# A change to a kernel

A Trainium2 kernel in raw Bass. Each change is traced through the code before it is run; then its result is given, and at the end why.

## The inputs

From the reference program:

~~~python
D_MODEL = 1024
BATCH = 1
SEQ = 256
DEPTH = 2
N_MIXERS = 2
N_RG_LAYERS = (DEPTH + 1) // 2
N_AT_LAYERS = DEPTH // 2
NORM_EPS = 1e-6
LRU_WIDTH = D_MODEL
LRU_N_BLOCKS = 4
LRU_BLOCK_W = LRU_WIDTH // LRU_N_BLOCKS
CONV_WIDTH = 4
LRU_C = 8.0
A_MIN, A_MAX = 0.9, 0.999
ATT_WIDTH = D_MODEL
N_HEADS = 8
HEAD_DIM = ATT_WIDTH // N_HEADS
ROT_DIM = HEAD_DIM // 4
ROPE_THETA = 500000.0
MOBA_BLOCK = 256
MOBA_TOPK = 3
Q_CHUNK = 16
kernel_name = "hybrid_rglru_moba_gated"
_drawn_inputs = setup_inputs
def setup_inputs(seed: int = 0) -> dict:
    key = jax.random.key(seed)
    ks = jax.random.split(key, 20)
    na, nb = N_RG_LAYERS, N_AT_LAYERS
    f32 = jnp.float32
    def nrm(k, shape, fan_in):
        return jax.random.normal(k, shape, f32) * (fan_in ** -0.5)
    a_c = jax.random.uniform(ks[9], (na, LRU_WIDTH), f32, A_MIN, A_MAX)
    a0 = a_c ** (1.0 / LRU_C)
    lam = jnp.log(a0) - jnp.log1p(-a0)
    return {
        "x": jax.random.normal(ks[0], (BATCH, SEQ, D_MODEL), f32),
        "rg_norm": 1.0 + 0.02 * jax.random.normal(ks[1], (na, D_MODEL), f32),
        "rg_w_in": nrm(ks[2], (na, D_MODEL, 2 * LRU_WIDTH), D_MODEL),
        "rg_conv_w": nrm(ks[3], (na, CONV_WIDTH, LRU_WIDTH), CONV_WIDTH),
        "rg_conv_b": 0.01 * jax.random.normal(ks[4], (na, LRU_WIDTH), f32),
        "rg_w_rgate": nrm(ks[5], (na, LRU_N_BLOCKS, LRU_BLOCK_W, LRU_BLOCK_W), LRU_BLOCK_W),
        "rg_b_rgate": 0.01 * jax.random.normal(ks[6], (na, LRU_N_BLOCKS, LRU_BLOCK_W), f32),
        "rg_w_igate": nrm(ks[7], (na, LRU_N_BLOCKS, LRU_BLOCK_W, LRU_BLOCK_W), LRU_BLOCK_W),
        "rg_b_igate": 0.01 * jax.random.normal(ks[8], (na, LRU_N_BLOCKS, LRU_BLOCK_W), f32),
        "rg_lambda": lam,
        "rg_w_out": nrm(ks[10], (na, LRU_WIDTH, D_MODEL), LRU_WIDTH),
        "at_norm": 1.0 + 0.02 * jax.random.normal(ks[11], (nb, D_MODEL), f32),
        "at_w_in": nrm(ks[12], (nb, D_MODEL, 4 * ATT_WIDTH), D_MODEL),
        "at_w_out": nrm(ks[13], (nb, ATT_WIDTH, D_MODEL), ATT_WIDTH),
        "final_norm": 1.0 + 0.02 * jax.random.normal(ks[14], (D_MODEL,), f32),
    }
def setup_inputs(seed=0):
    import zlib
    import numpy as np
    out = dict(_drawn_inputs(seed))
    spreads = {}
    factors = {'rg_norm': 6.063,
     'rg_b_rgate': 8.0,
     'rg_b_igate': 8.0,
     'at_norm': 8.0,
     'final_norm': 2.879}
    for name, (base, spread) in spreads.items():
        noise = np.random.default_rng([zlib.crc32(name.encode()), seed]).standard_normal(out[name].shape)
        drawn = base * np.exp(spread * noise) if base else spread * noise
        out[name] = __import__('jax').numpy.asarray(drawn.astype(out[name].dtype))
    for name, factor in factors.items():
        out[name] = (out[name] * factor).astype(out[name].dtype)
    return out
~~~

## The kernel

This version passes the check below. Parts that the changes do not touch are left out, as marked.

~~~python
from contextlib import ExitStack
import numpy as np
import concourse.bass as bass
from concourse import mybir
from concourse.alu_op_type import AluOpType as ALU
D = 1024
T = 256
P = 128
KT = D // P
WARM = 14
NPIECE = 4
TT = T // P
NR = 4
CW = D // NR
HT = CW // P
TAPS = 4
# ... lines 17 to 21 left out
NCONST = TAPS + 4
CHUNK = KT * CW
GCHUNK = HT * 2 * CW
S_XQ, S_GK, S_RV, S_OG, S_O2 = range(5)
NSLOT = 5
# ... lines 27 to 29 left out
def build(nc, x_t, w_xq, w_gk, w_ri, w_v, w_og, w_o2, consts, gains, rope, ident_mask, out_t):
    ctx = ExitStack()
    with ctx:
        def sb(name, cols, dt=F32):
            return ctx.enter_context(nc.sbuf_tensor(name, [P, cols], dt))
        def sem(name):
            return ctx.enter_context(nc.semaphore(name))
        raw = [sb(f"raw{j}", CHUNK) for j in range(NSLOT)]
        whi = [sb(f"whi{j}", CHUNK, F32R) for j in range(NSLOT)]
        wlo = [sb(f"wlo{j}", CHUNK, F32R) for j in range(NSLOT)]
        xt = sb("xt", KT * T)
        hhi, hlo = sb("hhi", KT * T, F32R), sb("hlo", KT * T, F32R)
        sq = sb("sq", KT * T)
        con = sb("con", NR * HT * NCONST)
# ... lines 44 to 46 left out
        ones = sb("ones", P)
        ssum = sb("ssum", T)
        xn, gs = sb("xn", HT * T), sb("gs", HT * T)
        zeros = sb("zeros", 2 * T, BF16)
        warm = sb("warm", 1)
        eps, minus1 = sb("eps", 1), sb("minus1", NR * HT)
        half_b = sb("half_b", NR * HT * 2)
        lam = sb("lam", 6 * NR * HT)
        c4 = sb("c4", NR * HT * 2)
# ... lines 56 to 62 stand in the diff
        tr, ti, tg = sb("tr", HT * T), sb("ti", HT * T), sb("tg", HT * T)
        av, a2 = sb("av", HT * T), sb("a2", HT * T)
        mv, ix = sb("mv", HT * T), sb("ix", HT * T)
        uu, hh = sb("uu", HT * T), sb("hh", HT * T)
        sg, yy = sb("sg", HT * T), sb("yy", HT * T)
        yhi, ylo = sb("yhi", HT * T, F32R), sb("ylo", HT * T, F32R)
        qk = sb("qk", TT * 4 * P)
        rt, vv = mv, ix
        qT, kT = tr, ti
        pr = sb("pr", HT * 3 * P)
        pT = sb("pT", HT * 3 * P)
# ... lines 74 to 76 left out
        W = [psum(f"work{i}") for i in range(4)]
        A = [psum(f"acc{i}") for i in range(4)]
        def v3(t, n, m, at=0):
            return t[:, at:at + n * m].rearrange("p (n m) -> p n m", n=n)
        def f(t):
            return t.bitcast(F32)
        g_rg, g_at, g_fin = (gn[:, i * KT:(i + 1) * KT] for i in range(3))
        cos_t, sin_t = (rp[:, i * TT * HALF:(i + 1) * TT * HALF] for i in range(2))
        ident, mask = idm[:, 0:P], idm[:, P:2 * P]
        raw_in = [sem(f"raw_in{j}") for j in range(NSLOT)]
        x_in = [sem(f"x_in{c}") for c in range(NPIECE)]
        w0_in = [sem(f"w0_in{c}") for c in range(2)]
        hi_rdy = [sem(f"hi_rdy{j}") for j in range(NSLOT)]
# ... lines 90 to 102 stand in the diff
             "pT_v o_done out_w out_rdy").split())
        block = ctx.enter_context(nc.Block())
        @block.sync
        def _(sp):
            def load(j, n, dram, at, words=CHUNK, first=False):
                if not first:
                    sp.wait_ge(hi_rdy[j], n)
                    sp.wait_ge(lo_rdy[j], n)
                sp.dma_start(raw[j][:, 0:words],
                             dram[bass.ds(at, 1), :, :].rearrange("a p c -> p (a c)")).then_inc(raw_in[j], 16)
# ... lines 113 to 124 left out
            load(S_OG, 0, w_og, 0, first=True)
            load(S_O2, 0, w_o2, 0, first=True)
# ... lines 127 to 132 stand in the diff
                if r > 1:
# ... lines 134 to 155 stand in the diff
            sp.wait_ge(out_w, 4 * 16)
        @block.gpsimd
        def _(pool):
            pool.memset(zeros[:, :], 0.0).then_inc(const_rdy, 1)
            pool.memset(ones[:, :], 1.0).then_inc(const_rdy, 1)
            pool.memset(eps[:, :], EPS).then_inc(const_rdy, 1)
            pool.memset(minus1[:, :], -1.0).then_inc(const_rdy, 1)
            ts, tt = pool.tensor_scalar, pool.tensor_tensor
# ... lines 164 to 178 left out
            def log_sigmoid():
# ... lines 180 to 191 left out
                chain(tt(L[4], L[4], L[5], ALU.add))
                c43 = v3(c4, L8, 2)
# ... lines 194 to 200 stand in the diff
                        pool.wait_ge(ss_done, n)
# ... lines 202 to 208 stand in the diff
                return pe.matmul(o, w, x, start=start, stop=stop, skip_group_check=True)
            def split3(o, ahi, alo, bhi, blo, start, stop):
                mm(o, ahi, bhi, start=start)
                mm(o, ahi, blo)
                return mm(o, alo, bhi, stop=stop)
# ... lines 214 to 225 stand in the diff
                    if wait_h:
                        pe.wait_ge(h_hi, (wait_h - 1) * KT + k + 1)
                        pe.wait_ge(h_lo, (wait_h - 1) * KT + k + 1)
                    for m in range(HT):
                        w = slice(k * CW + m * P, k * CW + m * P + P)
                        h = slice(k * T, (k + 1) * T)
# ... lines 232 to 242 stand in the diff
                    for t in range(TT):
                        w = slice(k * CW, (k + 1) * CW)
                        h = slice(k * T + t * P, k * T + t * P + P)
                        last = split3(bank[:, t * CW:(t + 1) * CW], hhi[:, h], hlo[:, h], whi[j][:, w], wlo[j][:, w],
                                      k == 0 and t == 0, k == KT - 1)
                last.then_inc(used[j], 1)
            def clear_acc():
# ... lines 250 to 260 stand in the diff
                        last = split3(A[c // 2][:, (c % 2) * T:(c % 2 + 1) * T], whi[j][:, w], wlo[j][:, w],
                                      y_hi[:, y], y_lo[:, y], False, last_of_layer and k == HT - 1)
                    if last_of_layer and c % 2 == 1 and c < KT - 1:
                        last.then_inc(out_done, 1)
                last.then_inc(used[j], 1)
            def sum_squares(n, bank):
                pe.wait_ge(ssum_step, (n + 1) * (KT - 1))
                for t in range(TT):
                    last = mm(bank[:, t:t + 1], ssum[:, t * P:(t + 1) * P], ones[:, 0:1], start=t == 0, stop=True)
                last.then_inc(ss_done, 1)
            def sum_all_squares():
                for k in range(KT):
                    if k % 2 == 0:
                        pe.wait_ge(sq_rdy, 2 * NPIECE + k // 2 + 1)
                    for t in range(TT):
                        last = mm(W[1][:, t:t + 1], sq[:, k * T + t * P:k * T + (t + 1) * P], ones[:, 0:1],
                                  start=k == 0 and t == 0, stop=k == KT - 1)
                last.then_inc(ss_done, 1)
            def broadcast_rms(n, bank):
                pe.wait_ge(diag_rdy, n + 1)
                mm(bank[:, 0:T], ones[:, :], diag[:, :], start=True, stop=True).then_inc(rb_done, 1)
            pe.wait_ge(const_rdy, 1)
            for i in range(WARM):
                mm(W[3][:, :], zeros[:, 0:P], zeros[:, :], start=True, stop=True)
            def gates(r, first=False):
                chunk_ready(S_RV, r)
                pe.wait_ge(xchi_rdy, r + 1)
                pe.wait_ge(xclo_rdy, r + 1)
                if first:
                    pe.wait_ge(rb_rdy, 1)
                else:
                    pe.wait_ge(tr_rdy, r)
                    pe.wait_ge(ti_rdy, r)
                for g in range(2):
                    for m in range(HT):
                        for k in range(HT):
                            w = slice(k * 2 * CW + g * CW + m * P, k * 2 * CW + g * CW + m * P + P)
                            x = slice(k * T, (k + 1) * T)
                            last = split3(W[2 + g][:, m * T:(m + 1) * T], whi[S_RV][:, w], wlo[S_RV][:, w],
                                          xchi[:, x], xclo[:, x], m == 0 and k == 0, k == HT - 1)
                    last.then_inc(used[S_RV] if g else r_done, 1)
            def next_branch(r):
                pe.wait_ge(xn_rdy, r)
                project(S_XQ, r, W[0])
            def this_gate(r):
# ... lines 306 to 312 stand in the diff
            pe.wait_ge(xn_rdy, 2)
            clear_acc()
            with pe.Fori(1, NR - 1) as r:
                next_branch(r + 1)
# ... lines 317 to 324 stand in the diff
                pe.wait_ge(pT_a, r + 1)
                pe.wait_ge(pT_v, r + 1)
                for h in range(HT):
                    mm(W[1][:, h * T:(h + 1) * T], vv[:, h * P:(h + 1) * P], pT[:, h * 3 * P:h * 3 * P + T], start=True)
# ... lines 329 to 355 stand in the diff
                    pe.wait_ge(rb_rdy, 2)
                else:
                    pe.wait_ge(y_rdy, r + NR)
                for b, g0 in ((0, 0), (1, 2)):
                    for h in range(HT):
                        for t in range(TT):
                            last = pe.transpose(W[b][:, h * T + t * P:h * T + (t + 1) * P],
# ... lines 363 to 390 stand in the diff
        @block.scalar
        def _(act):
            def split_hi(j, n, words=CHUNK, slot_free=False):
                act.wait_ge(raw_in[j], 16 * n if j == S_XQ else 16 * n + 16)
                if not slot_free:
                    act.wait_ge(used[j], n)
                nc.scalar.activation(whi[j][:, 0:words], raw[j][:, 0:words], ACT.Copy).then_inc(hi_rdy[j], 1)
# ... lines 398 to 440 left out
            def keep_rms(n, bank):
                act.wait_ge(rb_done, n + 1)
                nc.scalar.activation(rinv[:, :], bank[:, 0:T], ACT.Copy).then_inc(rb_rdy, 1)
# ... lines 444 to 470 stand in the diff
            nc.scalar.activation(warm[:, :], eps[:, :], ACT.Exp)
            def round1(r, first=False, last=False):
                def gate_tanh():
                    act.wait_ge(gn_rdy, r + 1)
                    if not first:
                        act.wait_ge(sg_rdy, r)
                    nc.scalar.activation(tg[:, :], gs[:, :], ACT.Tanh, scale=0.5).then_inc(tg_rdy, 1)
# ... lines 478 to 487 stand in the diff
                    if g == 1 and not first:
                        act.wait_ge(ix_rdy, r)
                    for m in range(HT):
                        ins = nc.scalar.activation(t[:, m * T:(m + 1) * T], W[2 + g][:, m * T:(m + 1) * T], ACT.Tanh,
                                                   bias=cb_a[:, m * 2 + g:m * 2 + g + 1], scale=0.5)
# ... lines 493 to 497 left out
                for i, (dst, rdy) in enumerate(((a2, a2_rdy), (av, a_rdy))):
                    for m in range(HT):
# ... lines 500 to 521 stand in the diff
                if last:
                    split_hi(S_GK, r + 1)
# ... lines 524 to 536 left out
            def token_scaled(dst, bank, rdy):
                for t in range(TT):
# ... lines 539 to 562 stand in the diff
                token_scaled(lambda t: vv[:, t * CW:(t + 1) * CW], W[3], v_rdy)
                act.wait_ge(t_done, r + 1)
                if not first:
# ... lines 566 to 573 stand in the diff
                        act.wait_ge(pT_done, 2 * r)
                        act.wait_ge(rc_rdy, 2 * r)
                    for t in range(TT):
                        s = slice(0, P) if t == 0 else slice(P, 3 * P)
# ... lines 578 to 595 stand in the diff
            rms(2, W[1])
        @block.vector
        def _(dve):
            tt, stt, ts = nc.vector.tensor_tensor, nc.vector.scalar_tensor_tensor, nc.vector.tensor_scalar
            def split_lo(j, n, words=CHUNK):
                dve.wait_ge(hi_rdy[j], n + 1)
                tt(wlo[j][:, 0:words], raw[j][:, 0:words], f(whi[j])[:, 0:words], ALU.subtract)\
                    .then_inc(lo_rdy[j], 1)
# ... lines 604 to 617 left out
            def inverse_rms(n):
# ... lines 619 to 623 left out
                for t in range(TT):
                    ins = ts(diag[:, t * P:(t + 1) * P], ident, rtok[:, TT + t:TT + t + 1], None, ALU.mult)
# ... lines 626 to 635 left out
            dve.sem_inc(lo_rdy[S_XQ], 1)
            def normalise(dst, bank):
# ... lines 638 to 651 stand in the diff
                    for m in range(HT):
                        dve.wait_ge(xc_init, HT * r + m + 1)
# ... lines 654 to 659 left out
            def conv_low(r):
                dve.wait_ge(xchi_rdy, r + 1)
                tt(xclo[:, :], xc[:, :], f(xchi)[:, :], ALU.subtract).then_inc(xclo_rdy, 1)
# ... lines 663 to 666 left out
            conv_low(0)
            split_lo(S_GK, 1)
# ... lines 669 to 697 stand in the diff
                dve.wait_ge(u_rdy, r + 1)
                dve.wait_ge(a_rdy, HT * (r + 1))
                for m in range(HT):
                    s = slice(m * T, (m + 1) * T)
                    nc.vector.tensor_tensor_scan(hh[:, s], av[:, s], uu[:, s], 0.0, ALU.mult, ALU.add)\
                        .then_inc(scan_rdy, 1)
# ... lines 704 to 711 stand in the diff
                if last:
                    split_lo(S_GK, r + 1)
# ... lines 714 to 724 left out
            for c in range(5):
                if c < 4:
                    residual(c, 0)
                if c > 0:
                    for k in (2 * c - 2, 2 * c - 1):
# ... lines 730 to 740 stand in the diff
            def table(t):
# ... lines 742 to 750 stand in the diff
                for i, (a, b) in enumerate(((x1v, cos_t), (x2v, sin_t), (x2v, cos_t), (x1v, sin_t))):
                    tt(rt5[:, i, :, :, :], a, table(b), ALU.mult).then_inc(rope_m, 1)
                dve.wait_ge(rope_m, 4 * r + 4)
                tt(x1v, rt5[:, 0, :, :, :], rt5[:, 1, :, :, :], ALU.subtract)
                tt(x2v, rt5[:, 2, :, :, :], rt5[:, 3, :, :, :], ALU.add).then_inc(rope_rdy, 1)
                if not first:
# ... lines 757 to 767 stand in the diff
                    tt(dia, dia, mask.rearrange("p (a m) -> p a m", a=1).to_broadcast([P, 2, P]), ALU.add)\
                        .then_inc(masked, 1)
                    dve.wait_ge(masked, 2 * r + h + 1)
                    nc.vector.reduce_max(mx[:, h * TT:h * TT + 1], W[b][:, 0:P], AX).then_inc(mx_rdy, 1)
                    nc.vector.reduce_max(mx[:, h * TT + 1:h * TT + 2], W[b][:, P:3 * P], AX).then_inc(mx_rdy, 1)
# ... lines 773 to 781 stand in the diff
                    dve.wait_ge(rc_rdy, 2 * r + h + 1)
# ... lines 783 to 797 stand in the diff
            dve.wait_ge(rb_done, 3)
            for k in range(KT):
                s = slice(k * T, (k + 1) * T)
                ins = stt(sq[:, s], xt[:, s], g_fin[:, k:k + 1], W[1][:, 0:T], ALU.mult, ALU.mult)
                if k % 2:
                    ins.then_inc(out_rdy, 1)
def kernel(x, rg_norm, rg_w_in, rg_conv_w, rg_conv_b, rg_w_rgate, rg_b_rgate, rg_w_igate, rg_b_igate, rg_lambda,
           rg_w_out, at_norm, at_w_in, at_w_out, final_norm):
    import concourse.bacc as bacc
    from concourse.bass_utils import run_bass_kernel_spmd
# ... lines 808 to 840 left out
    ins = [nc.dram_tensor(k, v.shape, mybir.dt.from_np(v.dtype), kind="ExternalInput").ap() for k, v in arrays.items()]
# ... lines 842 to 846 left out
~~~

## The check

Each version is built for the chip and then run in the instruction-level simulator with its race detector on. The run must end, and the outputs must be finite and agree with the reference within bounds. A version can fail by a data race, a semaphore race, a deadlock, NaN or inf, wrong values, a read of memory that it has not written, or a refusal by the build. The simulator fills memory that was never written with NaN and refuses most reads of bytes that still belong to an earlier tile.

## Change 1, to the kernel above

~~~diff
--- before.py
+++ after.py
@@ -56,7 +56,7 @@
         rinv = sb("rinv", T)
         rtok = sb("rtok", 2 * TT)
         diag = sb("diag", T)
-        con_v, con_a = sb("con_v", HT * NCONST), sb("con_a", HT * NCONST)
+        con_v = sb("con_v", HT * NCONST)
         cb_a = sb("cb_a", HT * 4)
         xc = sb("xc", CW * HT)
         xchi, xclo = sb("xchi", HT * T, F32R), sb("xclo", HT * T, F32R)
@@ -90,13 +90,13 @@
         lo_rdy = [sem(f"lo_rdy{j}") for j in range(NSLOT)]
         used = [sem(f"used{j}") for j in range(NSLOT)]
         (c_in, i_in, half_hi, half_lo, diag_rdy, rb_done, rb_rdy, const_rdy, sq_rdy, ss_done, std_rdy, h_hi, h_lo, c4_rdy, ssum_step, gn_rdy, xn_rdy, lam_abs, lam_step, hb_rdy, e_lam,
-         zero_done, con_v_rdy, con_a_rdy, cb_a_rdy, r_done, out_done, xc_init, conv_step, xchi_rdy,
+         zero_done, con_v_rdy, cb_a_rdy, r_done, out_done, xc_init, conv_step, xchi_rdy,
          xclo_rdy, tr_rdy, ti_rdy, tg_rdy, a_rdy, a2_rdy, a2c_rdy, m_rdy, ix_rdy, u_rdy, scan_rdy, sg_rdy, y_rdy,
          yhi_rdy, ylo_rdy, x1_rdy, rtok_rdy, q_rdy, k_rdy, v_rdy, rope_m, rope_rdy, t_done,
          qT_rdy, kT_rdy, s_done, masked, mx_rdy, nb_rdy, exp_rdy, rc_rdy, pr_rdy, pT_done, pT_a,
          pT_v, o_done, out_w, out_rdy) = (sem(n) for n in (
              "c_in i_in half_hi half_lo diag_rdy rb_done rb_rdy const_rdy sq_rdy ss_done std_rdy h_hi h_lo c4_rdy ssum_step gn_rdy xn_rdy lam_abs lam_step hb_rdy e_lam "
-             "zero_done con_v_rdy con_a_rdy cb_a_rdy r_done out_done xc_init conv_step xchi_rdy "
+             "zero_done con_v_rdy cb_a_rdy r_done out_done xc_init conv_step xchi_rdy "
              "xclo_rdy tr_rdy ti_rdy tg_rdy a_rdy a2_rdy a2c_rdy m_rdy ix_rdy u_rdy scan_rdy sg_rdy y_rdy "
              "yhi_rdy ylo_rdy x1_rdy rtok_rdy q_rdy k_rdy v_rdy rope_m rope_rdy t_done "
              "qT_rdy kT_rdy s_done masked mx_rdy nb_rdy exp_rdy rc_rdy pr_rdy pT_done pT_a "
@@ -127,6 +127,9 @@
             for r in range(1, NR):
                 if r == 1:
                     load(S_GK, r + 1, w_gk, r + 1)
+                elif r == 2:
+                    load(S_O2, 1, w_o2, 1)
+                    load(S_OG, 1, w_og, 1)
                 else:
                     load(S_OG, r - 1, w_og, r - 1)
                 load(S_XQ, r + 2, w_xq, r + 2)
@@ -134,22 +137,16 @@
                     load(S_GK, r + 1, w_gk, r + 1)
                 load(S_RV, r + 1, *((w_ri, r + 1, GCHUNK) if r < NR - 1 else (w_v, 0)))
             load(S_OG, NR - 1, w_og, NR - 1)
-            load(S_O2, 1, w_o2, 1)
-            load(S_GK, 5, w_gk, 5)
+            load(S_GK, NR + 1, w_gk, NR + 1)
             load(S_RV, NR + 1, w_v, 1)
-            load(S_OG, 4, w_og, 4)
-            for r in range(2, NR):
-                load(S_XQ, NR + r, w_xq, NR + r)
-                if r == 2:
-                    load(S_GK, NR + r, w_gk, NR + r)
-                    load(S_RV, NR + r, w_v, r)
-                    load(S_OG, NR + r - 1, w_og, NR + r - 1)
+            for r in range(1, NR):
+                load(S_OG, NR + r - 1, w_og, NR + r - 1)
+                if r > 1:
                     load(S_O2, r, w_o2, r)
-            load(S_GK, 7, w_gk, 7)
-            load(S_RV, NR + 3, w_v, 3)
-            load(S_OG, 6, w_og, 6)
-            load(S_O2, 3, w_o2, 3)
-            load(S_XQ, 8, w_xq, 8)
+                load(S_XQ, NR + 1 + r, w_xq, NR + 1 + r)
+                if r < NR - 1:
+                    load(S_GK, NR + 1 + r, w_gk, NR + 1 + r)
+                    load(S_RV, NR + 1 + r, w_v, 1 + r)
             for c in range(4):
                 sp.wait_ge(out_rdy, c + 1)
                 sp.dma_start(out_t[:, c * 2 * T:(c + 1) * 2 * T], sq[:, c * 2 * T:(c + 1) * 2 * T]).then_inc(out_w, 16)
@@ -194,7 +191,7 @@
                 ts(c43[:, :, 0], L[4], 4.0, None, ALU.mult).then_inc(c4_rdy, 1)
                 ts(c43[:, :, 1], L[4], 8.0, None, ALU.mult).then_inc(c4_rdy, 1)
             log_sigmoid()
-            for n in range(2):
+            def sum_tiles(n):
                 for k in range(1, KT):
                     pool.wait_ge(sq_rdy, n * NPIECE + k // 2 + 1)
                     if k == 1 and n:
@@ -202,7 +199,36 @@
                     if k > 1:
                         pool.wait_ge(ssum_step, n * (KT - 1) + k - 1)
                     a = sq[:, 0:T] if k == 1 else ssum[:, :]
-                    pool.tensor_tensor(ssum[:, :], a, sq[:, k * T:(k + 1) * T], ALU.add).then_inc(ssum_step, 1)
+                    tt(ssum[:, :], a, sq[:, k * T:(k + 1) * T], ALU.add).then_inc(ssum_step, 1)
+            def conv_start(r):
+                pool.wait_ge(con_v_rdy, r + 1)
+                pool.wait_ge(xn_rdy, r + 1)
+                for m in range(HT):
+                    c0 = m * NCONST
+                    ts(xc[:, m * T:(m + 1) * T], xn[:, m * T:(m + 1) * T], con_v[:, c0 + TAPS - 1:c0 + TAPS],
+                       con_v[:, c0 + TAPS:c0 + TAPS + 1], ALU.mult, ALU.add).then_inc(xc_init, 1)
+            def round1(r, first=False, last=False):
+                if not last:
+                    pool.wait_ge(ix_rdy, r + 1)
+                    conv_start(r + 1)
+                pool.wait_ge(tg_rdy, r + 1)
+                if not first:
+                    pool.wait_ge(y_rdy, r)
+                pool.scalar_tensor_tensor(sg[:, :], tg[:, :], 1.0, gs[:, :], ALU.add, ALU.mult).then_inc(sg_rdy, 1)
+                if not last:
+                    pool.wait_ge(hi_rdy[S_RV], r + 2)
+                    tt(wlo[S_RV][:, 0:GCHUNK], raw[S_RV][:, 0:GCHUNK], f(whi[S_RV])[:, 0:GCHUNK], ALU.subtract)\
+                        .then_inc(lo_rdy[S_RV], 1)
+                if first:
+                    pool.wait_ge(hi_rdy[S_O2], 1)
+                    tt(wlo[S_O2][:, :], raw[S_O2][:, :], f(whi[S_O2])[:, :], ALU.subtract).then_inc(lo_rdy[S_O2], 1)
+            sum_tiles(0)
+            conv_start(0)
+            round1(0, first=True)
+            with pool.Fori(1, NR - 1) as r:
+                round1(r)
+            round1(NR - 1, last=True)
+            sum_tiles(1)
         @block.tensor
         def _(pe):
             def mm(o, w, x, start=False, stop=False):
@@ -214,12 +240,12 @@
             def chunk_ready(j, n):
                 pe.wait_ge(hi_rdy[j], n + 1)
                 pe.wait_ge(lo_rdy[j], n + 1)
-            def project(j, n, bank, wait_h=0, between=None, at=KT // 2, halves=False):
+            def project(j, n, bank, wait_h=0, between={}, halves=False):
                 if not halves:
                     chunk_ready(j, n)
                 for k in range(KT):
-                    if between and k == at:
-                        between()
+                    if k in between:
+                        between[k]()
                     if halves and k % (KT // 2) == 0:
                         pe.wait_ge(half_hi, 2 * n + 2 * k // KT + 1)
                         pe.wait_ge(half_lo, 2 * n + 2 * k // KT + 1)
@@ -232,11 +258,11 @@
                         last = split3(bank[:, m * T:(m + 1) * T], whi[j][:, w], wlo[j][:, w], hhi[:, h], hlo[:, h],
                                       k == 0 and m == 0, k == KT - 1)
                 last.then_inc(used[j], 1)
-            def project_tok(j, n, bank, wait_h=0, between=None):
+            def project_tok(j, n, bank, wait_h=0, between={}):
                 chunk_ready(j, n)
                 for k in range(KT):
-                    if between and k == KT // 2:
-                        between()
+                    if k in between:
+                        between[k]()
                     if wait_h:
                         pe.wait_ge(h_hi, (wait_h - 1) * KT + k + 1)
                         pe.wait_ge(h_lo, (wait_h - 1) * KT + k + 1)
@@ -250,11 +276,13 @@
                 for a in A:
                     last = mm(a[:, :], zeros[:, 0:P], zeros[:, :], start=True)
                 last.then_inc(zero_done, 1)
-            def project_out(j, n, yn, last_of_layer=False, y_hi=yhi, y_lo=ylo):
+            def project_out(j, n, yn, last_of_layer=False, y_hi=yhi, y_lo=ylo, between={}):
                 chunk_ready(j, n)
                 pe.wait_ge(yhi_rdy, yn + 1)
                 pe.wait_ge(ylo_rdy, yn + 1)
                 for c in range(KT):
+                    if c in between:
+                        between[c]()
                     for k in range(HT):
                         w = slice(k * D + c * P, k * D + c * P + P)
                         y = slice(k * T, (k + 1) * T)
@@ -306,7 +334,7 @@
                 pe.wait_ge(gn_rdy, r)
                 project(S_GK, r, W[1])
             project(S_XQ, 0, W[0], wait_h=1, halves=True)
-            project(S_GK, 0, W[1], between=lambda: sum_squares(0, W[3]), at=5)
+            project(S_GK, 0, W[1], between={5: lambda: sum_squares(0, W[3])})
             broadcast_rms(0, W[3])
             project(S_XQ, 1, A[3], halves=True)
             gates(0, first=True)
@@ -317,8 +345,8 @@
                 this_gate(r)
                 gates(r)
                 project_out(S_OG, r - 1, r - 1)
+            gates(NR - 1)
             this_gate(NR - 1)
-            gates(NR - 1)
             project_out(S_OG, NR - 2, NR - 2)
             project_out(S_O2, 0, NR - 1, last_of_layer=True, y_hi=xchi, y_lo=xclo)
             def pv(r):
@@ -329,27 +357,21 @@
                     last = mm(W[1][:, h * T + P:(h + 1) * T], vv[:, CW + h * P:CW + (h + 1) * P],
                               pT[:, h * 3 * P + T:(h + 1) * 3 * P], stop=True)
                 last.then_inc(o_done, 1)
-            def round2(r, first=False):
+            def scores(r):
+                pe.wait_ge(qT_rdy, r + 1)
+                pe.wait_ge(kT_rdy, r + 1)
+                pe.wait_ge(v_rdy, r + 1)
+                for h, b in ((0, 3), (1, 0)):
+                    mm(W[b][:, 0:P], qT[:, h * T:h * T + P], kT[:, h * T:h * T + P], start=True, stop=True)
+                    mm(W[b][:, P:3 * P], qT[:, h * T + P:(h + 1) * T], kT[:, h * T:(h + 1) * T],
+                       start=True, stop=True).then_inc(s_done, 1)
+            def key(r):
+                pe.wait_ge(gn_rdy, r + NR)
+                project_tok(S_GK, r + NR, W[2])
+            def attend(r, first=False):
                 n = r + NR
                 if not first:
-                    pe.wait_ge(exp_rdy, 4 * r)
-                else:
-                    pe.wait_ge(xn_rdy, NR)
-                project_tok(S_XQ, n, W[0], wait_h=2 if first else 0)
-                if first:
-                    pe.wait_ge(gn_rdy, NR)
-                    sum_squares(1, W[1])
-                    pe.wait_ge(tr_rdy, NR)
-                    pe.wait_ge(ti_rdy, NR)
-                    project_tok(S_GK, n, W[2], between=lambda: broadcast_rms(1, W[1]))
-                    clear_acc()
-                else:
-                    pv(r - 1)
                     pe.wait_ge(pT_v, r)
-                    project_tok(S_GK, n, W[2])
-                if not first:
-                    pe.wait_ge(masked, 2 * r)
-                    pe.wait_ge(exp_rdy, 4 * r)
                 project_tok(S_RV, n, W[3])
                 pe.wait_ge(rope_rdy, r + 1)
                 if first:
@@ -363,28 +385,35 @@
                                                 qk[:, (t * 4 + g0 + h) * P:(t * 4 + g0 + h + 1) * P], ident)
                 last.then_inc(t_done, 1)
                 pe.wait_ge(k_rdy, r + 1)
-                project(S_OG, n - 1, W[2])
-                pe.wait_ge(qT_rdy, r + 1)
-                pe.wait_ge(kT_rdy, r + 1)
-                pe.wait_ge(v_rdy, r + 1)
-                for h, b in ((0, 3), (1, 0)):
-                    mm(W[b][:, 0:P], qT[:, h * T:h * T + P], kT[:, h * T:h * T + P], start=True, stop=True)
-                    mm(W[b][:, P:3 * P], qT[:, h * T + P:(h + 1) * T], kT[:, h * T:(h + 1) * T],
-                       start=True, stop=True).then_inc(s_done, 1)
-                if not first:
-                    project_out(S_O2, r, NR + r - 1)
-                pe.wait_ge(gn_rdy, n + 1)
-                for h in range(HT):
+                project(S_OG, n - 1, W[2], between={2: lambda: scores(r)})
+                for h, b in ((0, 1), (1, 3)):
                     pe.wait_ge(pr_rdy, 4 * r + 2 * h + 2)
                     for i in range(3):
                         s = slice((h * 3 + i) * P, (h * 3 + i + 1) * P)
-                        last = pe.transpose(W[1 + h][:, i * P:(i + 1) * P], pr[:, s], ident)
+                        last = pe.transpose(W[b][:, i * P:(i + 1) * P], pr[:, s], ident)
                     last.then_inc(pT_done, 1)
-            round2(0, first=True)
-            with pe.Fori(1, NR) as r:
-                round2(r)
-            pv(NR - 1)
-            project_out(S_XQ, 2 * NR, 2 * NR - 1, last_of_layer=True)
+            def next_query(r):
+                pe.wait_ge(exp_rdy, 4 * r)
+                project_tok(S_XQ, r + NR, W[0])
+            pe.wait_ge(xn_rdy, NR)
+            project_tok(S_XQ, NR, W[0], wait_h=2)
+            pe.wait_ge(gn_rdy, NR)
+            pe.wait_ge(tr_rdy, NR)
+            project_tok(S_GK, NR, W[2], between={1: lambda: sum_squares(1, W[1]), 5: lambda: broadcast_rms(1, W[1])})
+            clear_acc()
+            pe.wait_ge(ti_rdy, NR)
+            attend(0, first=True)
+            next_query(1)
+            pv(0)
+            with pe.Fori(1, NR - 1) as r:
+                key(r)
+                attend(r)
+                project_out(S_O2, r, NR + r - 1, between={KT // 2: lambda: pv(r)})
+                next_query(r + 1)
+            key(NR - 1)
+            attend(NR - 1)
+            project_out(S_O2, NR - 1, 2 * NR - 2, between={KT // 2: lambda: pv(NR - 1)})
+            project_out(S_XQ, 2 * NR, 2 * NR - 1, last_of_layer=True, y_hi=xchi, y_lo=xclo)
             pe.wait_ge(y_rdy, 2 * NR)
             sum_all_squares()
             broadcast_rms(2, W[1])
@@ -444,27 +473,14 @@
             rms(0, W[3])
             keep_rms(0, W[3])
             act.wait_ge(hb_rdy, 1)
-            def conv_constants(r):
-                nc.scalar.activation(con_a[:, :], v3(con, NR, HT * NCONST)[:, bass.ds(r, 1), :]
-                                     .rearrange("p a c -> p (a c)"), ACT.Copy).then_inc(con_a_rdy, 1)
-                act.wait_ge(con_a_rdy, r + 1)
             def gate_constants(r):
                 for src, at in ((half_b, 0), (c4, HT * 2)):
                     nc.scalar.activation(cb_a[:, at:at + HT * 2], v3(src, NR, HT * 2)[:, bass.ds(r, 1), :]
                                          .rearrange("p a c -> p (a c)"), ACT.Copy).then_inc(cb_a_rdy, 1)
                 act.wait_ge(cb_a_rdy, 2 * r + 2)
-            def conv_start(r):
-                act.wait_ge(xn_rdy, r + 1)
-                for m in range(HT):
-                    c0 = m * NCONST
-                    nc.scalar.activation(xc[:, m * T:(m + 1) * T], xn[:, m * T:(m + 1) * T], ACT.Identity,
-                                         bias=con_a[:, c0 + TAPS:c0 + TAPS + 1],
-                                         scale=con_a[:, c0 + TAPS - 1:c0 + TAPS]).then_inc(xc_init, 1)
             def conv_high(r):
                 act.wait_ge(conv_step, 6 * r + 6)
                 nc.scalar.activation(xchi[:, :], xc[:, :], ACT.Copy).then_inc(xchi_rdy, 1)
-            conv_constants(0)
-            conv_start(0)
             split_hi(S_GK, 1)
             conv_high(0)
             act.wait_ge(c4_rdy, 2)
@@ -478,10 +494,7 @@
                 if not first:
                     act.wait_ge(a_rdy, HT * r)
                 gate_constants(r)
-                if last:
-                    split_hi(S_O2, 0, slot_free=True)
-                    gate_tanh()
-                else:
+                if not last:
                     split_hi(S_XQ, r + 2)
                 for g, (t, rdy) in enumerate(((tr, tr_rdy), (ti, ti_rdy))):
                     act.wait_ge(used[S_RV] if g else r_done, r + 1)
@@ -500,22 +513,19 @@
                         c = cb_a[:, HT * 2 + m * 2 + 1 - i:HT * 2 + m * 2 + 2 - i]
                         nc.scalar.activation(dst[:, m * T:(m + 1) * T], tr[:, m * T:(m + 1) * T], ACT.Exp,
                                              bias=c, scale=c).then_inc(rdy, 1)
+                gate_tanh()
                 if not last:
-                    gate_tanh()
-                    act.wait_ge(conv_step, 6 * r + 6)
-                    conv_constants(r + 1)
-                    act.wait_ge(ix_rdy, r + 1)
-                    conv_start(r + 1)
+                    split_hi(S_RV, r + 1, GCHUNK)
                     if not first:
                         split_hi(S_GK, r + 1)
+                    conv_high(r + 1)
                 act.wait_ge(a2c_rdy, r + 1)
                 if not first:
                     act.wait_ge(u_rdy, r)
                 nc.scalar.activation(mv[:, :], a2[:, :], ACT.Sqrt, bias=1.0, scale=-1.0).then_inc(m_rdy, 1)
+                if first:
+                    split_hi(S_O2, 0, slot_free=True)
                 if not last:
-                    act.wait_ge(used[S_RV], r + 1)
-                    conv_high(r + 1)
-                    split_hi(S_RV, r + 1, GCHUNK, slot_free=True)
                     split_hi(S_OG, r, slot_free=first)
                 act.wait_ge(y_rdy, r + 1)
                 nc.scalar.activation((xchi if last else yhi)[:, :], yy[:, :], ACT.Copy).then_inc(yhi_rdy, 1)
@@ -539,24 +549,21 @@
                     ins = nc.scalar.activation(dst(t), bank[:, t * CW:(t + 1) * CW], ACT.Copy,
                                                scale=rtok[:, TT + t:TT + t + 1])
                 ins.then_inc(rdy, 1)
+            def query(r):
+                act.wait_ge(used[S_XQ], r + NR + 1)
+                token_scaled(lambda t: qk[:, t * 4 * P:t * 4 * P + CW], W[0], q_rdy)
+            def y_high(r, last=False):
+                act.wait_ge(y_rdy, NR + r + 1)
+                nc.scalar.activation((xchi if last else yhi)[:, :], yy[:, :], ACT.Copy).then_inc(yhi_rdy, 1)
             def round2(r, first=False, last=False):
                 n = r + NR
-                act.wait_ge(used[S_XQ], n + 1)
-                if not first:
-                    act.wait_ge(t_done, r)
-                token_scaled(lambda t: qk[:, t * 4 * P:t * 4 * P + CW], W[0], q_rdy)
+                split_hi(S_OG, n - 1)
                 if first:
-                    split_hi(S_OG, n - 1)
                     keep_rms(1, W[1])
-                else:
-                    split_hi(S_RV, n)
-                    act.wait_ge(y_rdy, n)
-                    nc.scalar.activation(yhi[:, :], yy[:, :], ACT.Copy).then_inc(yhi_rdy, 1)
-                    split_hi(S_OG, n - 1)
                 act.wait_ge(used[S_GK], n + 1)
                 token_scaled(lambda t: qk[:, t * 4 * P + CW:(t + 1) * 4 * P], W[2], k_rdy)
                 if not first:
-                    split_hi(S_O2, r, slot_free=True)
+                    split_hi(S_O2, r)
                 act.wait_ge(used[S_RV], n + 1)
                 if not first:
                     act.wait_ge(o_done, r)
@@ -566,8 +573,6 @@
                     act.wait_ge(s_done, 2 * r)
                 nc.scalar.activation(qT[:, :], W[0][:, :], ACT.Copy).then_inc(qT_rdy, 1)
                 split_hi(S_XQ, n + 1)
-                act.wait_ge(gn_rdy, n + 1)
-                nc.scalar.activation(tg[:, :], gs[:, :], ACT.Tanh, scale=0.5).then_inc(tg_rdy, 1)
                 for h, b in ((0, 3), (1, 0)):
                     act.wait_ge(nb_rdy, 2 * r + h + 1)
                     if not first:
@@ -578,18 +583,27 @@
                         nc.scalar.activation(pr[:, h * 3 * P + s.start:h * 3 * P + s.stop], W[b][:, s], ACT.Exp,
                                              bias=nb[:, h * TT + t:h * TT + t + 1], scale=SCALE,
                                              accum_out=rs[:, h * TT + t:h * TT + t + 1]).then_inc(exp_rdy, 1)
+                act.wait_ge(pT_done, 2 * r + 1)
+                nc.scalar.activation(pT[:, 0:3 * P], W[1][:, 0:3 * P], ACT.Copy).then_inc(pT_a, 1)
+                act.wait_ge(gn_rdy, n + 1)
+                nc.scalar.activation(tg[:, :], gs[:, :], ACT.Tanh, scale=0.5).then_inc(tg_rdy, 1)
                 if not last:
                     split_hi(S_GK, n + 1)
-                act.wait_ge(pT_done, 2 * r + 1)
-                if not first:
-                    act.wait_ge(o_done, r)
-                nc.scalar.activation(pT[:, 0:3 * P], W[1][:, 0:3 * P], ACT.Copy).then_inc(pT_a, 1)
+                    split_hi(S_RV, n + 1)
+                if first:
+                    query(r + 1)
+                    y_high(r)
+                elif not last:
+                    act.wait_ge(used[S_O2], r + 1)
+                    y_high(r)
+                    query(r + 1)
+                else:
+                    y_high(r, last=True)
+            query(0)
             round2(0, first=True)
             with act.Fori(1, NR - 1) as r:
                 round2(r)
             round2(NR - 1, last=True)
-            act.wait_ge(y_rdy, 2 * NR)
-            nc.scalar.activation(yhi[:, :], yy[:, :], ACT.Copy).then_inc(yhi_rdy, 1)
             for c in range(NPIECE):
                 act.wait_ge(x1_rdy, NPIECE + c + 1)
                 squares(c)
@@ -638,14 +652,14 @@
                 return tt(v3(dst, HT, T), v3(bank, HT, T),
                           rinv[:, :].rearrange("p (a t) -> p a t", a=1).to_broadcast([P, HT, T]), ALU.mult)
             def branch(r, bank):
+                nc.vector.tensor_copy(con_v[:, :], v3(con, NR, HT * NCONST)[:, bass.ds(r, 1), :]
+                                      .rearrange("p a c -> p (a c)")).then_inc(con_v_rdy, 1)
                 dve.wait_ge(used[S_XQ], r + 1)
                 normalise(xn, bank).then_inc(xn_rdy, 1)
             def gate(r):
                 dve.wait_ge(used[S_GK], r + 1)
                 normalise(gs, W[1]).then_inc(gn_rdy, 1)
             def conv(r):
-                nc.vector.tensor_copy(con_v[:, :], v3(con, NR, HT * NCONST)[:, bass.ds(r, 1), :]
-                                      .rearrange("p a c -> p (a c)")).then_inc(con_v_rdy, 1)
                 dve.wait_ge(con_v_rdy, r + 1)
                 dve.wait_ge(xn_rdy, r + 1)
                 for i in range(1, TAPS):
@@ -669,29 +683,24 @@
             def round1(r, first=False, last=False):
                 if not first:
                     split_lo(S_OG, r - 1)
-                def gate_silu():
-                    dve.wait_ge(tg_rdy, r + 1)
-                    dve.wait_ge(gn_rdy, r + 1)
-                    stt(sg[:, :], tg[:, :], 1.0, gs[:, :], ALU.add, ALU.mult).then_inc(sg_rdy, 1)
                 if not last:
                     branch(r + 1, A[3] if first else W[0])
                     split_lo(S_XQ, r + 2)
-                if not first:
-                    gate(r)
+                    if not first:
+                        gate(r)
                 dve.wait_ge(ti_rdy, r + 1)
                 if not first:
                     dve.wait_ge(u_rdy, r)
                 stt(ix[:, :], ti[:, :], 1.0, xc[:, :], ALU.add, ALU.mult).then_inc(ix_rdy, 1)
                 dve.wait_ge(a2_rdy, HT * (r + 1))
                 ts(a2[:, :], a2[:, :], 1.0, None, ALU.min).then_inc(a2c_rdy, 1)
-                gate_silu()
                 if last:
-                    split_lo(S_O2, 0)
+                    gate(r)
                 else:
                     conv(r + 1)
+                    conv_low(r + 1)
                     if not first:
                         split_lo(S_GK, r + 1)
-                    conv_low(r + 1)
                 dve.wait_ge(m_rdy, r + 1)
                 dve.wait_ge(ix_rdy, r + 1)
                 stt(uu[:, :], mv[:, :], 0.5, ix[:, :], ALU.mult, ALU.mult).then_inc(u_rdy, 1)
@@ -704,8 +713,6 @@
                 dve.wait_ge(scan_rdy, HT * (r + 1))
                 dve.wait_ge(sg_rdy, r + 1)
                 stt(yy[:, :], hh[:, :], 0.5, sg[:, :], ALU.mult, ALU.mult).then_inc(y_rdy, 1)
-                if not last:
-                    split_lo(S_RV, r + 1, GCHUNK)
                 dve.wait_ge(yhi_rdy, r + 1)
                 y_hi, y_lo = (xchi, xclo) if last else (yhi, ylo)
                 tt(y_lo[:, :], yy[:, :], f(y_hi)[:, :], ALU.subtract).then_inc(ylo_rdy, 1)
@@ -730,11 +737,12 @@
                         dve.wait_ge(x1_rdy, c)
                         h_low(k, g_at, 1)
             inverse_rms(1)
-            def silu_out(r):
+            def silu_out(r, last=False):
                 dve.wait_ge(o_done, r + 1)
                 stt(yy[:, :], W[1][:, :], 0.5, sg[:, :], ALU.mult, ALU.mult).then_inc(y_rdy, 1)
                 dve.wait_ge(yhi_rdy, NR + r + 1)
-                tt(ylo[:, :], yy[:, :], f(yhi)[:, :], ALU.subtract).then_inc(ylo_rdy, 1)
+                y_hi, y_lo = (xchi, xclo) if last else (yhi, ylo)
+                tt(y_lo[:, :], yy[:, :], f(y_hi)[:, :], ALU.subtract).then_inc(ylo_rdy, 1)
             qk4 = qk[:, :].rearrange("p (t g d) -> p t g d", t=TT, g=4)
             x1v, x2v = qk4[:, :, :, 0:HALF], qk4[:, :, :, HALF:ROT]
             rt5 = rt[:, :].rearrange("p (i t g d) -> p i t g d", i=4, t=TT, g=4)
@@ -742,9 +750,8 @@
                 return t.rearrange("p (t a d) -> p t a d", t=TT, a=1).to_broadcast([P, TT, 4, HALF])
             def round2(r, first=False, last=False):
                 n = r + NR
-                split_lo(S_RV, n)
-                if not first:
-                    silu_out(r - 1)
+                if first:
+                    split_lo(S_RV, n)
                 split_lo(S_OG, n - 1)
                 dve.wait_ge(q_rdy, r + 1)
                 dve.wait_ge(k_rdy, r + 1)
@@ -757,11 +764,6 @@
                     split_lo(S_O2, r)
                 dve.wait_ge(t_done, r + 1)
                 nc.vector.tensor_copy(kT[:, :], W[1][:, :]).then_inc(kT_rdy, 1)
-                split_lo(S_XQ, n + 1)
-                if first:
-                    dve.wait_ge(rb_rdy, 2)
-                dve.wait_ge(used[S_OG], n)
-                normalise(gs, W[2]).then_inc(gn_rdy, 1)
                 for h, b in ((0, 3), (1, 0)):
                     dve.wait_ge(s_done, 2 * r + h + 1)
                     dia = W[b][:, :].rearrange("p (n m) -> p n m", n=2)[:, :, 0:P]
@@ -773,9 +775,6 @@
                     dve.wait_ge(mx_rdy, 4 * r + 2 * h + 2)
                     ts(nb[:, h * TT:(h + 1) * TT], mx[:, h * TT:(h + 1) * TT], -SCALE, None, ALU.mult)\
                         .then_inc(nb_rdy, 1)
-                dve.wait_ge(tg_rdy, NR + r + 1)
-                dve.wait_ge(gn_rdy, n + 1)
-                stt(sg[:, :], tg[:, :], 1.0, gs[:, :], ALU.add, ALU.mult).then_inc(sg_rdy, 1)
                 for h in range(HT):
                     dve.wait_ge(exp_rdy, 4 * r + 2 * h + 2)
                     nc.vector.reciprocal(rc[:, h * TT:(h + 1) * TT], rs[:, h * TT:(h + 1) * TT]).then_inc(rc_rdy, 1)
@@ -783,15 +782,27 @@
                     for t in range(TT):
                         s = slice(h * 3 * P, h * 3 * P + P) if t == 0 else slice(h * 3 * P + P, (h + 1) * 3 * P)
                         ts(pr[:, s], pr[:, s], rc[:, h * TT + t:h * TT + t + 1], None, ALU.mult).then_inc(pr_rdy, 1)
+                if first:
+                    split_lo(S_XQ, n + 1)
+                if first:
+                    dve.wait_ge(rb_rdy, 2)
+                dve.wait_ge(used[S_OG], n)
+                normalise(gs, W[2]).then_inc(gn_rdy, 1)
+                dve.wait_ge(pT_done, 2 * r + 2)
+                nc.vector.tensor_copy(pT[:, 3 * P:6 * P], W[3][:, 0:3 * P]).then_inc(pT_v, 1)
+                if not first:
+                    split_lo(S_XQ, n + 1)
+                dve.wait_ge(tg_rdy, NR + r + 1)
+                dve.wait_ge(gn_rdy, n + 1)
+                stt(sg[:, :], tg[:, :], 1.0, gs[:, :], ALU.add, ALU.mult).then_inc(sg_rdy, 1)
                 if not last:
                     split_lo(S_GK, n + 1)
-                dve.wait_ge(pT_done, 2 * r + 2)
-                nc.vector.tensor_copy(pT[:, 3 * P:6 * P], W[2][:, 0:3 * P]).then_inc(pT_v, 1)
+                    split_lo(S_RV, n + 1)
+                silu_out(r, last)
             round2(0, first=True)
             with dve.Fori(1, NR - 1) as r:
                 round2(r)
             round2(NR - 1, last=True)
-            silu_out(NR - 1)
             for c in range(4):
                 residual(c, 1)
             inverse_rms(2)
~~~

### Trace

1. Inventory, in diff order.
 - `con_a` and `con_a_rdy` go. `con_v` stays.
 - SP: O2 chunk 1 loads earlier; round-two loads are reordered.
 - Pool: `sum_tiles(n)`; new `conv_start` (writes `xc`), `sg`, and the low splits of RV 1..3 and O2 0.
 - PE: `between` becomes a dict; `gates(3)` precedes `this_gate(3)`; round two is split into `key`, `attend`, `scores`, `next_query`, `pv`. The P transposes go to W[1] and W[3].
 - ACT: `conv_start` removed; `gate_tanh`, RV and GK splits move; `query`, `y_high` added; the last y uses `xchi`.
 - DVE: `con_v` copy moves into `branch`; `gate_silu`, O2 0 and RV splits leave round one; round two is reordered.

2. SP counts. OG: 1, 2, 3, then 4, 5, 6. O2: 1, 2, 3. XQ: 3, 4, 5, 6, 7, 8. GK: 2, 3, 4, 5, 6, 7. RV: 2, 3, 4 (`w_v, 0`), 5 (`w_v, 1`), 6, 7 (`w_v, 1 + r` = 2, 3). No chunk is missing or doubled.

3. Does SP order block? `load(S_O2, 1)` needs hi and lo O2 at 1: ACT and Pool supply both in round one, r=0. `load(S_OG, 1)` needs DVE's split at the start of r=1. RV 5 needs lo RV 5, from `if first: split_lo(S_RV, n)`. OG 4, XQ 6, GK 6, RV 6 need splits of OG 3, XQ 5, GK 5, RV 5, all in `round2(0)`. OG 5, O2 2, XQ 7, GK 7, RV 7 need splits in `round2(1)`; OG 6, O2 3, XQ 8 need splits in `round2(2)`. Each wait points to an earlier split than the load's consumer.

4. Two engines increment `lo_rdy[S_RV]`: can a wait be met by the wrong one? Pool's increment for chunk 1 follows `hi_rdy[S_RV]` 2, which follows `used[S_RV]` 1, and `gates(0)` had waited for lo 1. DVE's chunk 4 follows `used[S_RV]` 4, so lo is already 4. O2 is alike: DVE's second follows `used[S_O2]` 1. The chain is strict. The splitter of RV 0 lo and RV 4 hi is in left-out lines.

5. `xc` on Pool: `pool.wait_ge(ix_rdy, r + 1)` then `conv_start(r + 1)`. Old readers of `xc` after `conv(r)` are `conv_high(r)`, `conv_low(r)` and the `ix` operation. `ix` ran after `ti_rdy`, which needs PE to have waited `xclo_rdy`; `conv_low` had waited `xchi_rdy`. All three are finished.

6. Is `con_v` or `xn` overwritten while Pool reads? `branch(r+1)` writes both at the start of DVE `round1(r)`. DVE's `conv(r)` had waited `xc_init, HT * r + m + 1`, so Pool's read is over. The new content is announced by `con_v_rdy` and `xn_rdy`, both waited on by Pool. `branch(0, ...)` is in left-out lines; `conv` still waits `con_v_rdy`.

7. `sg` on Pool reads `tg`, `gs`. ACT rewrites `tg` after `sg_rdy, r`. DVE's `gate(r)` rewrites `gs`; DVE waited `sg_rdy` r in the previous round before `yy`. Pool rewrites `sg` after `y_rdy, r`. In round two DVE writes `sg` after having itself waited `sg_rdy` 4. No removed wait is missing.

8. Round-one cycle check, r=0. DVE: `ix`, `a2c`, `conv(1)` awaiting `xc_init` 3. Pool supplies that after `ix_rdy` 1. ACT: exps, tanh (gn 1), RV 1 split (used RV 1), `conv_high(1)` awaiting `conv_step` 12, then sqrt. DVE `conv_low(1)` follows `xchi_rdy` 2, then waits `m_rdy`. ACT reaches sqrt with `a2c_rdy` 1 given earlier. It runs.

9. r=1, and r=3. PE's `gates(1)` needs lo RV 2 from Pool `round1(0)`, which depends on `tg_rdy` 1 and hi RV 2 only. At r=3 DVE's `gate(3)` waits `used[S_GK]` 4, now after `gates(3)`; it stands after the `ti_rdy` 4 and `a2_rdy` waits, both fed by `gates(3)`. Tanh then gets gn 4. `conv_high` overwrites `xchi` only after `split_hi(S_RV, ...)` waited for `used[S_RV]`.

10. Legality of Pool work. Operands `xn`, `con_v`, `tg`, `gs`, `raw`, `whi`, `wlo` are all SBUF. The Trainium skill's GPSIMD page bars only PSUM operands here, and each core works on its own 16 partitions, so elementwise chains cross no core. It does not list `scalar_tensor_tensor` for Pool; that remains a small doubt.

11. Start of round two. XQ 4 into W[0] after `xn_rdy` 4; GK 4 into W[2] after `tr_rdy` 4; `sum_squares` into W[1] after gn 4; RV 4 into W[3] after `ti_rdy` 4. `sum_squares` at k=1 needs `ssum_step` 14, from `sum_tiles(1)` once Pool ends round one. The broadcast at k=5 needs DVE's `inverse_rms(1)`, issued before `round2(0)`. `clear_acc` follows h, so the first residuals have read A.

12. Banks within a trip. Scores go to W[3] after `v_rdy` and W[0] after `qT_rdy`, between k=1 and k=2 of an accumulation in W[2]; the PSUM page clears bits per bank, so the partial sum is safe. Transposes h=0 enter W[1] after `pr_rdy` 4r+2, past the `kT` copy; h=1 enter W[3] after 4r+4, which needs all exps. RV into W[3] next trip waits `pT_v, r`. XQ into W[0] waits `exp_rdy, 4 * r`. GK into W[2] waits `gn_rdy, r + NR`, the normalise of W[2]. `pv` into W[1] waits `pT_a`; the next transposes wait `y_rdy, r + NR`.

13. Removed waits. `t_done, r` before `query`: ACT already waited `t_done, r + 1` before qT of the prior trip. `o_done, r` before `pT_a`: ACT waits it earlier before v. DVE's half of `pT` follows its `o_done` wait in `silu_out(r-1)`. `pT_done, 2 * r` still protects `pr`.

14. `yhi`: `y_high(0)` follows `split_hi(S_OG, 3)`, which waited `used[S_OG]` 3, the last reader of the old value. `y_high(1)` waits `used[S_O2]` 2, the reader of `y_high(0)`. At r=3 `xchi` is written after `used[S_O2]` 1, long past. DVE's low half waits `yhi_rdy`, and uses `xclo` for the last.

15. Round-two cycles. Trip 0: PE `next_query(1)` needs XQ 5 lo, placed before gs; ACT `query(1)` then `y_high(0)`; PE `pv(0)` feeds `o_done` 1. Trip 1: PE `project_out(S_O2, 1)` needs `yhi_rdy` 5, already given, and inside it `pv(1)` needs both `pT` halves, issued before ACT waits `used[S_O2]` 2. DVE's `silu_out(1)` gets `o_done` 2, ACT does `y_high(1)` before `query(2)`. Trip 3: `y_high(3, last)` meets `y_rdy` 8, and PE waits `yhi_rdy` 8. Nothing circular appears.

16. Weighing. No fault is found. The riskiest new access is Pool's `xc` write, closed by `pool.wait_ge(ix_rdy, r + 1)`; next is the P transpose in W[3], closed by `pe.wait_ge(pr_rdy, 4 * r + 2 * h + 2)`. The left-out lines and the Pool `scalar_tensor_tensor` leave some doubt. The version is expected to pass.

Verdict before the run: it passes the check (chance of passing: 80 in 100).

### Result

The version was refused by the build.

~~~text
ValueError: I-254: Engine Pool is invalid for TensorScalarPtr instruction. Must be DVE. A scalar_tensor_tensor runs only on the Vector engine (DVE), and the compiler refuses the program. Use nc.vector.scalar_tensor_tensor
  line 854, in kernel: build(nc, *ins, out)
  line 154, in build: @block.gpsimd
  line 227, in _: round1(0, first=True)
  line 217, in round1: pool.scalar_tensor_tensor(sg[:, :], tg[:, :], 1.0, gs[:, :], ALU.add, ALU.mult).then_inc(sg_rdy, 1)
~~~

## Trying a fix

The build refuses I-254: `pool.scalar_tensor_tensor(sg[:, :], ...)`, message line 217, becomes a TensorScalarPtr instruction, which Pool may not run; it runs only on DVE. Line 227, `round1(0, first=True)`, is the first call that reaches it. The change moved this gate product from DVE's `gate_silu` to Pool; step 10 left only a doubt here. A repair has to supply `(tg + 1) * gs` from operations Pool accepts. `ts` adds 1.0 into `sg`, and `tt` multiplies by `gs`; `conv_start(0)` with its `ts` calls was already traced. The second reads what the first wrote, so it needs a completion count, as `ssum_step` gives the sums: `sg_step`, `r + 1` for each round. Moving the product back to DVE would undo the offload. No other printed Pool line uses this operation.

~~~diff
--- before.py
+++ after.py
@@ -92,5 +92,5 @@
         (c_in, i_in, half_hi, half_lo, diag_rdy, rb_done, rb_rdy, const_rdy, sq_rdy, ss_done, std_rdy, h_hi, h_lo, c4_rdy, ssum_step, gn_rdy, xn_rdy, lam_abs, lam_step, hb_rdy, e_lam,
          zero_done, con_v_rdy, cb_a_rdy, r_done, out_done, xc_init, conv_step, xchi_rdy,
-         xclo_rdy, tr_rdy, ti_rdy, tg_rdy, a_rdy, a2_rdy, a2c_rdy, m_rdy, ix_rdy, u_rdy, scan_rdy, sg_rdy, y_rdy,
+         xclo_rdy, tr_rdy, ti_rdy, tg_rdy, a_rdy, a2_rdy, a2c_rdy, m_rdy, ix_rdy, u_rdy, scan_rdy, sg_step, sg_rdy, y_rdy,
          yhi_rdy, ylo_rdy, x1_rdy, rtok_rdy, q_rdy, k_rdy, v_rdy, rope_m, rope_rdy, t_done,
          qT_rdy, kT_rdy, s_done, masked, mx_rdy, nb_rdy, exp_rdy, rc_rdy, pr_rdy, pT_done, pT_a,
@@ -98,5 +98,5 @@
              "c_in i_in half_hi half_lo diag_rdy rb_done rb_rdy const_rdy sq_rdy ss_done std_rdy h_hi h_lo c4_rdy ssum_step gn_rdy xn_rdy lam_abs lam_step hb_rdy e_lam "
              "zero_done con_v_rdy cb_a_rdy r_done out_done xc_init conv_step xchi_rdy "
-             "xclo_rdy tr_rdy ti_rdy tg_rdy a_rdy a2_rdy a2c_rdy m_rdy ix_rdy u_rdy scan_rdy sg_rdy y_rdy "
+             "xclo_rdy tr_rdy ti_rdy tg_rdy a_rdy a2_rdy a2c_rdy m_rdy ix_rdy u_rdy scan_rdy sg_step sg_rdy y_rdy "
              "yhi_rdy ylo_rdy x1_rdy rtok_rdy q_rdy k_rdy v_rdy rope_m rope_rdy t_done "
              "qT_rdy kT_rdy s_done masked mx_rdy nb_rdy exp_rdy rc_rdy pr_rdy pT_done pT_a "
@@ -215,5 +215,7 @@
                 if not first:
                     pool.wait_ge(y_rdy, r)
-                pool.scalar_tensor_tensor(sg[:, :], tg[:, :], 1.0, gs[:, :], ALU.add, ALU.mult).then_inc(sg_rdy, 1)
+                ts(sg[:, :], tg[:, :], 1.0, None, ALU.add).then_inc(sg_step, 1)
+                pool.wait_ge(sg_step, r + 1)
+                tt(sg[:, :], sg[:, :], gs[:, :], ALU.mult).then_inc(sg_rdy, 1)
                 if not last:
                     pool.wait_ge(hi_rdy[S_RV], r + 2)
~~~

Both new operations are kinds Pool already runs in this kernel. `sg_step` rises once per round and is waited at `r + 1`; `sg_rdy` still rises once, after both reads of `tg` and `gs`, so its waiters keep their counts. The new semaphore takes the place of the removed `con_a_rdy`, and no SBUF is added. The refusal came before anything ran, so a race or deadlock of the reordered rounds may still be hidden; the trace and a recount show none. Chance of passing: 77 in 100.

The patched version failed with a data race.

~~~text
RaceCondition: Single-core race (core 0)
READ(sg) without proper synchronization with prior op WRITE(sg) which is DVE instruction #137, but this READ is only synchronized with DVE instructions through #136.
Prior Instruction I-2533 : DVE TensorScalarPtr wait:S[gn_rdy]>=5 out=[dt.float32@sg_set:[[512, 128], [1, 512]]] in=[dt.float32@tg_set:[[512, 128], [1, 512]], 1, dt.float32@gs_set:[[512, 128], [1, 512]]] op0=AluOpType.add reverse0=False op1=AluOpType.mult reverse1=False apply_transpose=False is_tensor_scalar_addr=False is_scalar_tensor_tensor=True is_tensor_tensor_scan=False negate_second_output=False  update:S[sg_rdy]++1
[cut]
~~~

### A second try, on top of the first

The first fault is gone: the build accepts the Pool pair, and another fault that the refusal hid now shows. The prior operation, I-2533, is DVE instruction #137, the `stt` that writes `sg` under `gn_rdy` 5, so `n + 1` with `n = NR`: `round2(0)`. The reader is cut from the message; by the code it is the `stt` in `silu_out(0)` on the same engine. The change moved that call from the next trip to the end of its own. Between them stand only the waits of the two `split_lo` calls and `o_done`, and none follows the write, hence order through #136 only. A repair can supply a wait for the write's own increment. Pool gives `sg_rdy` four, trip `r` adds one: `NR + r + 1`. Placed in `silu_out`, it covers every trip.

~~~diff
--- before.py
+++ after.py
@@ -741,4 +741,5 @@
             inverse_rms(1)
             def silu_out(r, last=False):
+                dve.wait_ge(sg_rdy, NR + r + 1)
                 dve.wait_ge(o_done, r + 1)
                 stt(yy[:, :], W[1][:, :], 0.5, sg[:, :], ALU.mult, ALU.mult).then_inc(y_rdy, 1)
~~~

The wait puts each read of `sg` in `silu_out` after the write of its own trip. It cannot block: Pool's four increments are done, and DVE has issued the trip's increment before it reaches the wait. Other printed same-engine pairs that moved, on `con_v` and `gs`, have waits. No space or semaphore is added. The run stopped in the first trip of round two, so a later race may remain in trips one to three or the tail. Chance of passing: 80 in 100.

The patched version passed the check.

The passing run bears out the wait on `sg_rdy`, `NR + r + 1`, for the printed program; the patched version was not run on a chip. The patch cures both faults, and each new wait follows the increment of the write it guards. Pool keeps the gate product, at the price of one more instruction and one more wait. The first forecast's "the trace and a recount show none" was false, since `silu_out` still lacked its wait.

## Why change 1 failed

The deciding rule comes from the build's message: Pool does not accept a `scalar_tensor_tensor`, whatever its operands, memory and semaphores are. The version before the change issued the same arithmetic in `gate_silu` through `stt`, which is `nc.vector.scalar_tensor_tensor`. That choice of engine protected it. The build refuses the failing version, so no program exists and nothing reaches a chip.

The second rule is about order within one engine. The VectorE page of the Trainium skill says that a read after a write on that engine is not safe by program order alone. Before the change, `silu_out(r - 1)` ran in the next trip. The wait `dve.wait_ge(rc_rdy, 2 * r + h + 1)`, on increments issued after the write of `sg`, stood between the write and that read. With the call at the end of its own trip, and the `sg` write moved below those waits, no wait between the write and the read depended on the write.

The trace in hindsight. Step 10 went wrong. It said that the GPSIMD page "bars only PSUM operands here" and left the opcode as "a small doubt", so it took the lack of a prohibition as permission. The printed code gave a warning: Pool's aliases are `ts, tt = pool.tensor_scalar, pool.tensor_tensor`, the Vector block binds `scalar_tensor_tensor`, and the `+` line is the first printed Pool use of it. The VectorE page also names that instruction among those of its own engine.

Step 7 checked the readers of `sg` in round one, and for round two only that the write is in order. The second run stopped at the read in `silu_out`. In the last trip the two instructions are even neighbours, behind `dve.wait_ge(o_done, r + 1)` alone, and `pv` does not depend on the write of `sg`. The patched version waits there for the write's own increment. Step 16's "No fault is found" was too broad.

Step 9's "only" is false as well: before the RV split, Pool's `round1(0)` also waits for `ix_rdy` 1 and, in `conv_start(1)`, for `con_v_rdy` 2 and `xn_rdy` 2. DVE supplies all three in its own `round1(0)`, so the slip hides no deadlock.

To carry over. When a change moves an instruction to another engine, check that this engine accepts the instruction itself as well as its operands. On Pool, `scalar_tensor_tensor` is refused where `tensor_scalar` and `tensor_tensor` pass. When a change brings a read closer to a write on the same engine, check that an explicit drain of that engine, or a wait that cannot be met before the write has finished, still stands between them; the wait's increment may be the write's own or, like `rc_rdy` here, one ordered after it.
